# Two-layer transformer trunk with attention and product-key expert retrieval

A Trainium2 kernel in Tile, and a series of changes to it. Each change is traced through the code, then its result is given.

The kernel runs two layers over a one-block stream P and a two-block stream S. In `chain`, Python generators picked by `run_tasks` interleave modulation chunks, projections, attention, the output projection and the top-16 expert query of both streams; TensorE writes PSUM banks, which ScalarE and VectorE evacuate. `experts` then loops over 128 key chunks for S with split F32R matmuls into four `acc` banks, while those of P's 128 slots that `chain` has not yet stepped through are gathered by index through the `ugt` and `vgt` rings. Residual rows pass between phases through DRAM tiles in `st.x`, and P's normalised input for the next layer is prepared by `next_norm`. Semaphores and slot grants come from the tracked reads and writes of each tile, with a few scheduling-only edges added by `issue_after`.

## The inputs

The reference program's inputs, by name, type and shape:

~~~text
x_prompt: float32 [1, 128, 1024]
x_sample: float32 [1, 256, 1024]
cache_diff_k: float32 [1, 2, 128, 4, 2, 32]
cache_diff_v: float32 [1, 2, 128, 4, 64]
cache_gqa_k: float32 [1, 2, 128, 2, 64]
cache_gqa_v: float32 [1, 2, 128, 2, 64]
c: float32 [1, 1024]
c_ctx: float32 [1024]
ada_w: float32 [2, 1024, 6144]
ada_b: float32 [2, 6144]
norm1_g: float32 [2, 1024]
norm2_g: float32 [2, 1024]
w_in: float32 [2, 1024, 2048]
sgu_norm_g: float32 [2, 256]
sgu_w: float32 [2, 4, 128, 128]
sgu_b: float32 [2, 4, 128]
diff_lq1: float32 [2, 32]
diff_lk1: float32 [2, 32]
diff_lq2: float32 [2, 32]
diff_lk2: float32 [2, 32]
diff_subln_g: float32 [2, 64]
gqa_qnorm_g: float32 [2, 64]
gqa_knorm_g: float32 [2, 64]
w_out: float32 [2, 1024, 1024]
peer_wq: float32 [2, 1024, 1024]
peer_subkeys: float32 [2, 2, 128, 64]
peer_u: float32 [2, 16384, 1024]
peer_v: float32 [2, 16384, 1024]
final_g: float32 [1024]
~~~

## The kernel

This version passes the check below. Parts that the changes do not touch are left out, as marked.

~~~python
import math
from contextlib import ExitStack
import concourse.bass as bass
import concourse.tile as tile
from concourse import mybir
from concourse.masks import make_identity
from concourse._compat import with_exitstack
F32 = mybir.dt.float32
BF16 = mybir.dt.bfloat16
F16 = mybir.dt.float16
F32R = mybir.dt.float32r
I32 = mybir.dt.int32
U32 = mybir.dt.uint32
AF = mybir.ActivationFunctionType
ALU = mybir.AluOpType
AX = mybir.AxisListType
D = 1024
KC = D // 128
DEPTH = 2
PAST = 128
NKEYS = 128
PH = 8
TOPK = 16
NSLOT = PH * TOPK
EPS = 1e-6
NEG = -3.0e38
DSCALE = 32 ** -0.5
GSCALE = 64 ** -0.5
GSC = 16384.0
NRAW, NHL, NG, NUG, NVG = 4, 7, 5, 3, 3
EARLY, SLOT_COST, ADA_COST, P_START, S_START, P_RATE = (24, 20), 5.0, 12.0, (-4.0, 0.0), (8.0, 2.0), 1.0
CANDS = ((0, 1, 16, 0), (1, 1, 8, 16), (2, 2, 8, 24), (4, 4, 4, 40), (8, 8, 1, 56))
NROW = 256 + 64 + 64 + 64 + 4 * 32
POFF = 20000
EHEAD = (128, 128)
AFREE = 6
SPJ, SPQ = 1, 0
CN, CP, CA, CW, CQ, CT = 6.0, 2.0, 0.8, 9.0, 1.0, (2.0, 0.4, 2.0)
TICK, PTOFF = (0, 0), (1000, 0)
JOINT, JC = (0, 0), (16.0, 1.0, 5.0)
ADA0 = (30.0, 15.0, 300)
NEWT = (1, 0, 0)
EFREE = (0, 24)
AOFF, DOFF = 5000, 0
LEFT, LCOST = 0, 5.0
FIN, PFIN = (110, 110), (126, 126)
RW, RWP = 'tile', 'tile'
NA, AW, C0, AWID, PACE = (16, 16), 3.5, 0, 3, (0.42, 0.44)
SETS = ((), range(0, 16), range(0, 8), range(8, 16), range(0, 16, 2), range(0, 24, 3), range(0, 32, 4), range(0, 128, 8),
        range(0, 128, 5), range(48, 64), range(48, 64, 2), range(16, 18), range(16, 20), range(16, 24), range(16, 32, 2),
        range(48, 64, 4), range(16, 128, 6), range(16, 128, 12))
V4 = (0, 8, 16, 48, 50, 52, 54, 56, 58, 60, 62), (0, 6, 12, 18, 48, 50, 52, 54, 56, 58, 60, 62)
NACT = (1, 1)
PSET = ((), (1, 2, 1, 2, 2), (1, 2, 1, 3, 1), (1, 2, 2, 2, 1), (1, 1, 2, 2, 2))
ALT, TOUCH = (0, 0), (0, 0)
WR, S5, KB_, CPS, WIN, DPOS = (4, 4), (4, 5), (4, 5), 0, 0, 0
CPSETS = ((2, 3, 3), (1, 3, 4), (2, 4, 2), (1, 4, 3), (3, 3, 2))
LOFF, PLOW, PLATE, ADAS = 0, (-1, -1), 0, 0
SOFF, PS = 0, (0, 0)
GRP, DGELU = 4, 1
PEV, DGB, PK = (0, 0), 2, (1, 0)
NB, SHA = (24, 24), (0.45, 0.9)
TCK = dict(schedule_with_timeline_sim=True)
HOOK = []
class Follow:
    def __init__(self, eng):
        self.eng, self.last = eng, None
    def __getattr__(self, name):
        f = getattr(self.eng, name)
        def g(*a, **k):
            self.last = f(*a, **k)
            for h in HOOK:
                h(self.last)
            return self.last
        return g
class Stream:
    def __init__(self, name, nb, row, blk0, past):
        self.name, self.nb, self.row, self.blk0, self.past = name, nb, row, blk0, past
        self.T = nb * 128
        self.NK = nb + (1 if past else 0)
        self.KT = self.NK * 128
        self.next, self.hT = {}, None
@with_exitstack
def trunk_kernel(ctx, tc, xin, silu_c, wts, adab, ccol, crow, finalg, rope, ohc, io2, skt,
                 sgut, lkT, lv, ut, ug, vg, y, ck_d, cv_d, ck_g, cv_g):
    nc = tc.nc
    V, A, TE, SY, GP = nc.vector, nc.scalar, nc.tensor, nc.sync, nc.gpsimd
    cp = ctx.enter_context(tc.tile_pool(name="cp", bufs=1))
    pp = ctx.enter_context(tc.tile_pool(name="pp", bufs=1))
    sp = ctx.enter_context(tc.tile_pool(name="sp", bufs=2))
    gpool = ctx.enter_context(tc.tile_pool(name="gpool", bufs=1))
    sm = ctx.enter_context(tc.tile_pool(name="sm", bufs=4))
    dpool = ctx.enter_context(tc.tile_pool(name="dpool", bufs=2, space=bass.MemoryType.DRAM))
    V, TE, A, GP = Follow(V), Follow(TE), Follow(A), Follow(GP)
    cur = {}
    def bank(name, st=None):
        if st is not None and name + st.name in cur["tags"]:
            name += st.name
        tag, n = cur["tags"][name]
        return cur["psum"].tile([128, 512], F32, tag=tag, name=name, bufs=n)
    def psum_phase(es, name, tags):
        cur["psum"] = es.enter_context(tc.tile_pool(name=name, bufs=1, space=bass.MemoryType.PSUM, reuse_waits=RWP))
        cur["tags"] = {n: (t, k) for t, (k, names) in tags.items() for n in names}
    def evac(out, in_, scale=1.0):
        A.activation(out, in_, AF.Copy, scale=scale)
    ident = cp.tile([128, 128], F32, name="ident")
    make_identity(nc, ident)
    mhalf = cp.tile([128, 16], F32, name="mhalf")
    GP.memset(mhalf, -0.5)
    sT = cp.tile([128, KC, 32], F32, name="sT")
    SY.dma_start(sT, silu_c)
    A.activation(sT, sT, AF.Silu)
    rows16 = cp.tile([128, 2, 16, 16], F16, name="rows16")
    c15 = cp.tile([128, NSLOT], U32, name="c15")
    GP.memset(c15, 15)
    c1 = cp.tile([128, 8], U32, name="c1")
    GP.memset(c1, 1)
    ropet = cp.tile([128, 2, 96], F32, name="ropet")
    P = Stream("p", 1, 0, 0, False)
    S = Stream("s", 2, 1, 1, True)
    P.x = [xin[0]]
    S.x = [xin[1], xin[2]]
    def rstd_of(ss, n, width, newton=False):
        r = sm.tile([128, 8], F32, name="rstd")
        r = r[:, 0:width]
        V.tensor_scalar(r, ss, 1.0 / n, EPS, op0=ALU.mult, op1=ALU.add)
        if newton:
            i, t = sm.tile([128, 8], U32, name="rsqi")[:, 0:width], sm.tile([128, 8], F32, name="rsqt")[:, 0:width]
            V.tensor_tensor(i, r.bitcast(U32), c1[:, 0:width], op=ALU.logical_shift_right)
            V.tensor_scalar(i, i, -1.0, float(0x5f3759df), op0=ALU.mult, op1=ALU.add)
            yv = i.bitcast(F32)
            for _ in range(3):
                V.tensor_tensor(t, yv, yv, op=ALU.mult)
                V.scalar_tensor_tensor(t, t, -0.5, r, op0=ALU.mult, op1=ALU.mult)
                V.scalar_tensor_tensor(yv, t, 1.5, yv, op0=ALU.add, op1=ALU.mult)
            return yv
        GP.tensor_tensor(r, r, mhalf[:, 0:width], op=ALU.pow)
        return r
    def transposes(cols, st=None):
        pt = bank("pt", st)
        for i, c in enumerate(cols):
            TE.transpose(pt[:, i * 128:(i + 1) * 128], c, ident)
        return pt
    class Layer:
        pass
    def new_layer(l):
        L = Layer()
        L.l, L.have = l, set()
        L.lam_init = 0.8 - 0.6 * math.exp(-0.3 * l)
        L.modT = sp.tile([128, 4, KC, 2], F32, name="modT")
        L.cc = sp.tile([128, 20], F32, name="cc")
        A.dma_start(L.cc, ccol[l])
        L.grow = dpool.tile([2, 2, D], F32, name="grow")
        return L
    def ada_chunk(L, j, pieces):
        which, half = divmod(j, 2)
        L.have.add(j)
        ab = sm.tile([128, 128], F32, name="ab", bufs=2)
        A.dma_start(ab, adab[L.l, j])
        ps = bank("pada")
        k = 0
        for w in pieces:
            for kk in range(w.shape[1]):
                for q in range(4):
                    TE.matmul(ps[32 * q:32 * q + 32, 0:128], sT[:, k, :], w[:, kk, q * 128:(q + 1) * 128],
                              start=(k == 0), stop=(k == KC - 1), tile_position=(0, 32 * q))
                k += 1
        row = sm.tile([128, 128], F32, name="row", bufs=2)
        V.tensor_tensor(row, ps[:, 0:128], ab, op=ALU.add)
        if which in (2, 5):
            for r in range(2):
                SY.dma_start(L.grow[which // 3, r, half * 512:half * 512 + 512].rearrange("(q c) -> q c", q=4),
                             row.rearrange("(q r) c -> q r c", r=32)[:, r, :])
            return
        pt = transposes([row])
        pv = pt[:, 0:128].rearrange("p (q r) -> p q r", r=32)[:, :, 0:2]
        m = {0: 0, 1: 1, 3: 2, 4: 3}[which]
        dst = L.modT[:, m, half * 4:(half + 1) * 4, :]
        if m % 2:
            g = L.cc[:, (m // 2) * 8 + half * 4:(m // 2) * 8 + half * 4 + 4]
            V.scalar_tensor_tensor(dst, pv, 1.0, g[:, :, None].to_broadcast([128, 4, 2]), op0=ALU.add, op1=ALU.mult)
        else:
            V.tensor_copy(dst, pv)
    def gate_half(L, which, half, row, gb):
        src = L.grow[which, row:row + 1, half * 512:half * 512 + 512]
        A.dma_start(gb, src.to_broadcast([128, 512]))
    class Retrieval:
        LAG = GRP
        def __init__(self, l):
            self.l, self.n = l, 0
            self.dots, self.wgt = {}, {}
            self.acc = self.pe = None
            self.gelu = False
        def gather(self, table, s, name, bufs):
            t = gpool.tile([128, D], F32, name=name, bufs=bufs)
            GP.indirect_dma_start(out=t, out_offset=None, in_=table[self.l],
                                  in_offset=bass.IndirectOffsetOnAxis(ap=P.ei[:, s:s + 1], axis=0))
            return t
        def slot_u(self, s):
            t = self.gather(ug, s, "ugt", NUG)
            if s % GRP == 0:
                self.d = sm.tile([128, GRP], F32, name="dots")
            d, q = self.d, s % GRP
            V.scalar_tensor_tensor(t, t, 1.0, P.h2, op0=ALU.mult, op1=ALU.mult, accum_out=d[:, q:q + 1])
            if q == GRP - 1:
                z, gate = sm.tile([128, GRP], F32, name="gz"), P.gate[:, s + 1 - GRP:s + 1]
# ... lines 207 to 217 left out
        def slot_v(self, s):
            t = self.gather(vg, s, "vgt", NVG)
            w = self.wgt[s // GRP][:, s % GRP:s % GRP + 1]
            if self.pe:
                dg = self.pool.tile([128, 128], F32, name="dg", bufs=DGB)
# ... lines 223 to 228 left out
            if self.acc is None:
                self.acc = gpool.tile([128, D], F32, name="pacc")
                V.tensor_scalar(self.acc, t, w, None, op0=ALU.mult)
            else:
                V.scalar_tensor_tensor(self.acc, t, w, self.acc, op0=ALU.mult, op1=ALU.add)
        def step(self):
            if self.n < NSLOT:
                self.slot_u(self.n)
            if self.LAG <= self.n < NSLOT + self.LAG:
                self.slot_v(self.n - self.LAG)
            self.n += 1
        def upto(self, n):
            while self.n < n:
                self.step()
    def chain(L, early_ada, Ln, R0):
        l = L.l
        with ExitStack() as es:
            tp = es.enter_context(tc.tile_pool(name=f"tp{l}", bufs=1, reuse_waits=RW))
# ... lines 247 to 255 left out
            def s512(st, name, w=512):
                t = tp.tile([128, 512], F32, tag="s512" + st.name, name=name, bufs=S5[0] if st is P else S5[1])
                return t[:, 0:w]
            def keysw(st, name):
                return tp.tile([128, st.KT], F32, tag="keys" + st.name, name=name, bufs=KB_[1] if st.past else KB_[0])
            def load_x(st, b, eng=SY):
                t = tp.tile([128, D], F32, tag="x" + st.name, name="x", bufs=st.nb)
                eng.dma_start(t, st.x[b])
                st.xs[b] = t
            def wpiece(i, p, st, ll=l, ring=None):
                r = ring or st
                t = tp.tile([128, 1024], F32, tag="w" + r.name, name="w", bufs=WR[r.past])
                cur["w"] = SY.dma_start(t, wts[ll, i, :, p * 1024:(p + 1) * 1024]).ins
                return t
            def kpieces(i, st, ll=l, ring=None):
                return [wpiece(i, p, st, ll, ring).rearrange("p (k n) -> p k n", n=512) for p in range(4)]
            if TOUCH[l]:
                for tag, w, n in (("xs", 1024, 2), ("ws", 1024, 4), ("cr", NROW, 1), ("sgu", 512, 1), ("sk", 256, 1)):
                    tp.tile([128, w], F32, tag=tag, name=tag, bufs=n)
# ... lines 275 to 278 left out
            cr = tp.tile([128, NROW], F32, name="cr")
            sgu = tp.tile([128, 4, 128], F32, name="sgu")
            sk = tp.tile([128, 256], F32, name="sk")
            nlam = tp.tile([128, 1], F32, name="nlam")
            subg = tp.tile([128, 64], F32, name="subg")
            def params(eng):
# ... lines 285 to 291 left out
                pr = sm.tile([128, 2, 32], F32, name="pr", bufs=1)
                V.tensor_tensor(pr, lq[:, :, 0, :], lq[:, :, 1, :], op=ALU.mult)
                sl_ = sm.tile([128, 2], F32, name="sl")
# ... lines 295 to 307 left out
            def late_params():
                with tc.issue_after(cur["w"]):
                    params(SY)
                yield 0.0
            def ada(M, js, cost, free=12):
                for j in js:
                    while j >= free and not cur["queried"]:
                        yield 3
                    ada_chunk(M, j, kpieces(j, P, M.l, S if M.l == 0 and j in (1, 3) else P))
                    yield cost
            def need(*js):
                while not L.have.issuperset(js):
                    yield 1.0
            def normed_T(st, n, hT, blocks):
                yield from need(*range(6 * n, 6 * n + 4))
                for b in blocks:
                    xn = st.xs[b]
                    ss = sm.tile([128, 1], F32, name="ss")
                    A.activation(s512(st, "junk").bitcast(BF16), xn, AF.Square, accum_out=ss)
                    r = rstd_of(ss, D, 1, newton=NEWT[0] and st.past and n == 1 or NEWT[2])
                    if n == 0:
                        V.tensor_scalar(xn, xn, r, None, op0=ALU.mult)
                    else:
                        if b == 0:
                            xm = tp.tile([128, st.nb, D], F32, name="xm", tag="mixT" + st.name)
                        A.activation(xm[:, b], xn, AF.Copy, scale=r)
                        xn = xm[:, b]
                    for g in range(2):
                        pt = bank("pt", st)
                        for q in range(4):
                            k = g * 4 + q
                            TE.transpose(pt[:, q * 128:(q + 1) * 128], xn[:, k * 128:(k + 1) * 128], ident)
                        for q in range(4):
                            k = g * 4 + q
                            o = hT[:, k, b * 128:(b + 1) * 128]
                            i = pt[:, q * 128:(q + 1) * 128]
                            sca = L.modT[:, 2 * n + 1, k, st.row:st.row + 1]
                            shi = L.modT[:, 2 * n, k, st.row:st.row + 1]
                            if q % 2:
                                A.activation(o, i, AF.Identity, bias=shi, scale=sca)
                            else:
                                V.tensor_scalar(o, i, sca, shi, op0=ALU.mult, op1=ALU.add)
                    yield CN
            def mm_tok(i, rows, st, name="mm"):
# ... lines 352 to 374 left out
            def head_rstd(st, src, n):
                sq = s512(st, "sq", n * 64)
                A.activation(sq, src, AF.Square)
                ss = sm.tile([128, 8], F32, name="ssq")
                V.tensor_reduce(ss[:, 0:n], sq.rearrange("p (h d) -> p h d", d=64), axis=AX.X, op=ALU.add)
                return rstd_of(ss[:, 0:n], 64, n, newton=NEWT[1] and st.past and n == 4)
            def qknorm(st, ps, n, gain, out):
                r = head_rstd(st, ps, n)
                ov = out.rearrange("p (h d) -> p h d", d=64)
                pv = ps.rearrange("p (h d) -> p h d", d=64)
                V.tensor_tensor(ov, pv, r[:, :, None].to_broadcast([128, n, 64]), op=ALU.mult)
                V.tensor_tensor(ov, ov, gain[:, None, :].to_broadcast([128, n, 64]), op=ALU.mult)
            def alloc_mix(st):
                n = st.name
                st.dqT = tp.tile([128, 2, st.T], F32, name=f"dqT{n}")
                st.dkT = tp.tile([128, 2, st.KT], F32, name=f"dkT{n}")
                st.gqT = tp.tile([128, 4, st.T], F32, name=f"gqT{n}")
                st.gkT = tp.tile([128, st.KT], F32, name=f"gkT{n}")
                st.v = tp.tile([128, st.NK, 384], F32, name=f"v{n}")
                st.mixT = tp.tile([128, KC, st.T], F32, name=f"mixT{n}", tag=f"mixT{n}")
            def post0(st, b, ps):
# ... lines 396 to 398 left out
                ss = sm.tile([128, 1], F32, name="ss")
# ... lines 400 to 449 left out
            def softmax_exp(st, ps, e, sums):
                nm = sm.tile([128, 1], F32, name="nm")
                V.tensor_reduce(nm, ps[:, 0:st.KT], axis=AX.X, op=ALU.max, negate=True)
                A.activation(e, ps[:, 0:st.KT], AF.Exp, bias=nm, accum_out=sums)
            def wT_of(st, w):
                pt = transposes([w[:, k * 128:(k + 1) * 128] for k in range(st.NK)], st)
                wT = keysw(st, "wT")
                evac(wT[:, 0:st.KT], pt[:, 0:st.KT])
                return wT
            def diff_head(st, b, h, po):
                sl = slice(b * 128, (b + 1) * 128)
                es_ = []
                sums = sm.tile([128, 2], F32, name="sums")
# ... lines 463 to 499 left out
            def gqa_head(st, b, h, po):
# ... lines 501 to 506 left out
                sums = sm.tile([128, 2], F32, name="sums")
# ... lines 508 to 544 left out
            def spawn(g, at):
                tasks.append([at, len(tasks), g])
            def run_tasks():
                live = tasks
                while live:
                    t = min(live, key=lambda t: (t[0], t[1]))
                    cur["now"] = t[0]
                    cost = next(t[2], None)
                    if cost is None:
                        live.remove(t)
                    else:
                        t[0] += cost
            def wout(st, blocks):
                for b in blocks:
                    load_x(st, b)
                yield from need(4, 5)
                for half in range(2):
                    hs = slice(half * 512, (half + 1) * 512)
                    pss = mm_tok(16 + half, [(st.mixT, b) for b in blocks], st)
                    g = s512(st, "wo")
                    gate_half(L, 0, half, st.row, g)
                    yield CW * st.nb
                    for b, ps in zip(blocks, pss):
                        t = s512(st, "wo")
                        V.tensor_tensor(t, ps, g, op=ALU.mult)
                        V.tensor_tensor(st.xs[b][:, hs], st.xs[b][:, hs], t, op=ALU.add)
                for b in blocks:
                    xd = dpool.tile([128, D], F32, name=f"x1{st.name}{b}")
                    SY.dma_start(xd, st.xs[b])
                    st.x[b] = xd
            def peer_q(st, h2T, qT):
                if st.past and SPQ:
                    wk = split_ring()
                for h in range(PH):
# ... lines 579 to 592 left out
                    evac(qT[:, h, :], ps[:, 0:st.T])
            def top16(src, sv, si, tmp):
                V.max(sv[:, 0:8], src)
                V.max_index(si[:, 0:8], sv[:, 0:8], src)
                V.match_replace(tmp, sv[:, 0:8], src, NEG)
                V.max(sv[:, 8:16], tmp)
                V.max_index(si[:, 8:16], sv[:, 8:16], tmp)
            def peer_topk(st, b, qT, gscale):
                alt = "01"[st.past if ALT[l] else st.past and b == 0]
                sv = tp.tile([128, PH, 2, 16], F32, name="sv", tag="sv" + alt)
                si = tp.tile([128, PH, 2, 16], U32, name="si", tag="si" + alt)
                ts_ = tp.tile([128, PH, 16], F32, name="ts", tag="ts" + alt)
                ti = tp.tile([128, PH, 16], U32, name="ti", tag="ti" + alt)
# ... lines 606 to 621 left out
                gate = tp.tile([128, PH, 16], F32, name="gate", tag="gate" + alt) if st.past else pp.tile([128, PH, 16], F32, name="gateP")
                V.tensor_tensor(gate, ts_, ts_[:, :, 0:1].to_broadcast([128, PH, 16]), op=ALU.subtract)
                A.activation(gate, gate, AF.Exp)
                gs = sm.tile([128, PH], F32, name="gs")
# ... lines 626 to 633 left out
                V.tensor_scalar(sh, pf, 56.0, 2.0, op0=ALU.is_ge, op1=ALU.mult)
                V.scalar_tensor_tensor(sh, pf, 40.0, sh, op0=ALU.is_ge, op1=ALU.add)
                shi = s512(st, "shi", 128).bitcast(U32)
                V.scalar_tensor_tensor(shi, pf, 16.0, sh, op0=ALU.is_ge, op1=ALU.add)
                V.tensor_tensor(shi, c15, shi, op=ALU.logical_shift_right)
                V.tensor_tensor(shi, pos, shi, op=ALU.bitwise_and)
                key = s512(st, "key", 128).bitcast(F16).rearrange("p (x n) -> p x n", x=2)
                V.tensor_copy(key[:, 0], pf)
                V.tensor_copy(key[:, 1], shi)
                val = s512(st, "val", 128).bitcast(F16).rearrange("p (h x a) -> p h x a", h=PH, x=2)
                V.tensor_copy(val, si)
                V.tensor_tensor(val[:, :, 0, 1:16], si[:, :, 0, 1:16], si[:, :, 0, 0:15], op=ALU.subtract)
                v2 = s512(st, "v2", 256).bitcast(F16).rearrange("p (x g a h d) -> p x g a h d", x=2, g=2, a=16, h=4)
                for x in range(2):
                    for g in range(2):
                        A.activation(v2[:, x, g], val[:, 4 * g:4 * g + 4, x].rearrange("p h a -> p a h")[:, :, :, None]
                                     .to_broadcast([128, 16, 4, 2]), AF.Copy)
                eo = tp.tile([128, 2, NSLOT], F32, name="eo", tag="eo" + alt)
                for x in range(2):
                    for h0 in (0, 4):
                        eq = s512(st, "eq").bitcast(F16).rearrange("p (a n) -> p a n", a=16)
                        eqv = eq.rearrange("p a (h j) -> p a h j", h=4)
                        V.tensor_tensor(eqv, key[:, x, None, h0 * 16:h0 * 16 + 64].rearrange("p o (h j) -> p o h j", h=4)
                                        .to_broadcast([128, 16, 4, 16]),
                                        rows16[:, x, :, None, :].to_broadcast([128, 16, 4, 16]),
                                        op=ALU.is_equal if x else ALU.is_ge)
                        eq2 = eq.rearrange("p a (h j d) -> p (a h) j d", h=4, d=2)
                        V.tensor_tensor(eq2, eq2, v2[:, x, h0 // 4].rearrange("p a h d -> p (a h) d")[:, :, None, :]
                                        .to_broadcast([128, 64, 8, 2]), op=ALU.mult)
                        for w in (8, 4, 2):
                            V.tensor_tensor(eq[:, 0:w], eq[:, 0:w], eq[:, w:2 * w], op=ALU.add)
                        V.tensor_tensor(eo[:, x, h0 * 16:h0 * 16 + 64], eq[:, 0], eq[:, 1], op=ALU.add)
                yield CT[2]
                return gate.rearrange("p a b -> p (a b)"), eo
            R = Retrieval(l)
            cur["queried"] = False
            posts = (post0, post1, post2, post3)
            def stream(st):
                yield from head(st)
                if st.past and SPJ:
                    hl, wk = split_h(st), split_ring()
                for i, post in enumerate(posts):
# ... lines 676 to 684 left out
            def split_ring():
                return pp.tile([128, 4, 1024], F32R, name="wk", tag="G4")
            def split_w(wk, n, w):
                wh, wl = wk[:, 2 * (n % 2)], wk[:, 2 * (n % 2) + 1]
                A.activation(wh, w, AF.Copy)
                V.tensor_tensor(wl, w, wh.bitcast(F32), op=ALU.subtract)
                return wh, wl
            def split_h(st):
                if st is P:
                    hi = pp.tile([128, KC, st.T], F32R, name="hhp", tag="h2")
                    lo = tp.tile([128, KC, st.T], F32R, name="hlp", tag="xp", bufs=1)
                else:
                    hi = pp.tile([128, KC, st.T], F32R, name="hh", tag="hh")
                    lo = pp.tile([128, KC, st.T], F32R, name="hl", tag="hl")
# ... lines 699 to 733 left out
            def head(st):
                if not st.past and R0 is not None and LEFT:
                    while R0.n < NSLOT + R0.LAG:
                        yield 1.0
                    for half in range(2):
                        hs = slice(half * 512, (half + 1) * 512)
                        gb = s512(st, "gb")
                        gate_half(R0.L, 1, half, st.row, gb)
                        V.tensor_tensor(gb, R0.acc[:, hs], gb, op=ALU.mult)
                        V.tensor_tensor(st.xs[0][:, hs], st.xs[0][:, hs], gb, op=ALU.add)
                    xd = dpool.tile([128, D], F32, name="x2p")
                    SY.dma_start(xd, st.xs[0])
                    st.x[0] = xd
                elif st.next:
                    st.xs, st.next = st.next, {}
                else:
                    st.xs = {}
                    for b in range(st.nb):
                        load_x(st, b)
                if not st.past:
                    alloc_mix(st)
                    if st.hT is not None:
                        return
                hp = pp if st.past else tp
                st.hT = hp.tile([128, KC, st.T], F32, name=f"hT{st.name}")
                yield from normed_T(st, 0, st.hT, range(st.nb))
            def rest(st):
                hp = pp if st.past else tp
                st.h2T = hp.tile([128, KC, st.T], F32, name=f"hT{st.name}")
                if st.past:
                    st.hh = pp.tile([128, KC, st.T], F32R, name="hh", tag="hh")
                    st.hl = pp.tile([128, KC, st.T], F32R, name="hl", tag="hl")
                    st.i12 = pp.tile([128, 2, st.T], F16, name="i12")
                    st.gg = pp.tile([128, 2, st.T], F16, name="gg")
                blocks = range(st.nb)
                yield from attention(st, blocks)
                yield from wout(st, blocks)
                yield from normed_T(st, 1, st.h2T, blocks)
                if st.past:
                    cur["normed"] = V.last.ins
                if st.past:
                    for b in blocks:
                        sl = slice(b * 128, (b + 1) * 128)
                        A.activation(st.hh[:, :, sl], st.h2T[:, :, sl], AF.Copy)
                        V.tensor_tensor(st.hl[:, :, sl], st.h2T[:, :, sl], st.hh.bitcast(F32)[:, :, sl], op=ALU.subtract)
                qT = tp.tile([128, PH, st.T], F32, name="qT", tag="mixT" + st.name)
                yield from peer_q(st, st.h2T, qT)
                if st.past:
                    cur["queried"] = True
                    if TICK[l]:
                        tick = sm.tile([128, 1], F32, name="tick", bufs=1)
                        GP.tensor_copy(tick, qT[:, TICK[l] - 1, 0:1])
                        cur["tick"] = GP.last.ins
                    spawn(lower(ahead(), AOFF), cur["now"])
                    if Ln is not None and ADAS:
                        spawn(lower(ada(Ln, range(12), ADA_COST, AFREE), DOFF), cur["now"])
                if not st.past:
                    st.h2 = pp.tile([128, D], F32, name="h2", tag="h2")
                    for g in range(2):
                        pt = transposes([st.h2T[:, g * 4 + q, :] for q in range(4)], st)
                        evac(st.h2[:, g * 512:(g + 1) * 512], pt)
                    box = []
                    yield from lower(result(peer_topk(st, 0, qT, 0.5), box), PTOFF[l])
                    st.gate, eo = box[0]
                    ef = tp.tile([128, NSLOT], F32, name="ef")
                    V.scalar_tensor_tensor(ef, eo[:, 0], float(NKEYS), eo[:, 1], op0=ALU.mult, op1=ALU.add)
                    st.ei = pp.tile([128, NSLOT], I32, name="ei")
                    V.tensor_copy(st.ei, ef)
                    spawn(early(), cur["now"])
                    if Ln is not None and not ADAS:
                        spawn(lower(ada(Ln, range(12), ADA_COST, AFREE), DOFF), cur["now"])
                    return
                for b in blocks:
                    sl = slice(b * 128, (b + 1) * 128)
                    gate, eo = yield from peer_topk(st, b, qT[:, :, sl], GSC)
                    pt = transposes([eo[:, 0], eo[:, 1], gate], st)
                    V.tensor_copy(st.i12[:, :, sl], pt[:, 0:256].rearrange("p (a t) -> p a t", a=2))
                    V.tensor_copy(st.gg[:, 0, sl], pt[:, 256:384])
                    V.tensor_tensor(st.gg[:, 1, sl], pt[:, 256:384], st.gg[:, 0, sl], op=ALU.subtract)
            def ahead():
                for c in range(0, NA[l], 2):
                    ps = bank("mm", S)
                    for j in range(2):
                        t = tp.tile([128, 1024], F32, tag="ws", name="w", bufs=WR[1])
# ... lines 818 to 821 left out
                    if c == 0:
                        S.act = pp.tile([128, 16, S.T], F32, name="act", tag="G4")
                    A.activation(S.act[:, c:c + 2, :], ps.rearrange("p (j t) -> p j t", j=2), AF.Gelu_apprx_tanh)
                    yield AW * 2
            def lower(g, offset):
                while True:
                    with tc.high_priority(offset=-offset):
                        cost = next(g, None)
                    if cost is None:
                        return
                    yield cost
            def result(g, box):
                box.append((yield from g))
            def slower(g, rate):
                for cost in g:
                    yield cost / rate
            def early():
                while R.n < EARLY[l]:
                    while not cur["queried"] and R.n >= EFREE[l]:
                        yield 3
                    if cur["queried"] and PEV[l] and R.pe is None and R.n < EARLY[l] - R.LAG:
                        R.pool, R.pe, R.first, R.stop = tp, [bank("pe"), bank("pe")], True, EARLY[l] - R.LAG - 1
                    with ExitStack() as order:
                        if R.n >= EHEAD[l]:
                            order.enter_context(tc.issue_after(cur["normed"]))
                        with tc.high_priority(offset=-POFF):
                            R.step()
                    yield SLOT_COST
                if R.pe is not None:
                    with tc.high_priority(offset=-POFF):
                        new = R.acc is None
                        if new:
                            R.acc = gpool.tile([128, D], F32, name="pacc")
                        for half, ps in enumerate(R.pe):
                            hs = slice(half * 512, (half + 1) * 512)
                            if new:
                                evac(R.acc[:, hs], ps)
                            else:
                                V.tensor_tensor(R.acc[:, hs], R.acc[:, hs], ps, op=ALU.add)
# ... lines 861 to 868 left out
            def left():
                R0.gelu = False
                while R0.n < NSLOT + R0.LAG:
                    R0.step()
                    yield LCOST
# ... lines 874 to 884 left out
    def experts(L, R, Ln):
        l = L.l
        last = l == DEPTH - 1
        with ExitStack() as es:
            bp = es.enter_context(tc.tile_pool(name=f"bp{l}", bufs=1, reuse_waits=RW))
            psum_phase(es, f"pb{l}", {"pG": (2, ("pG", "pada", "pt")), "pP": (2, ("pP",)), "acc": (4, ("acc",))})
            ohio = bp.tile([128, 128], F16, name="ohio")
            SY.dma_start(ohio, io2)
            i12 = bp.tile([128, 2, S.T, 2], F16, name="i12d")
            V.tensor_copy(i12, S.i12[:, :, :, None].to_broadcast([128, 2, S.T, 2]))
            gg = bp.tile([128, S.T, 2, 2], F16, name="ggd")
            for x in range(2):
                V.tensor_copy(gg[:, :, x], S.gg[:, x, :, None].to_broadcast([128, S.T, 2]))
            def raw(src):
                t = bp.tile([128, 1024], F32, tag="raw", name="raw", bufs=NRAW)
                SY.dma_start(t, src)
                return t
            def split(src):
                hi = bp.tile([128, 1024], F32R, tag="hl", name="hi", bufs=NHL)
                A.activation(hi, src, AF.Copy)
                lo = bp.tile([128, 1024], F32R, tag="hl", name="lo", bufs=NHL)
                V.tensor_tensor(lo, src, hi.bitcast(F32), op=ALU.subtract)
                return hi, lo
            G = {}
            def g_tile(i):
                tag = f"G{i % 5}"
                return (pp if tag == "G4" else bp).tile([128, 16, S.T], F32, tag=tag, name="G")
            def g_chunk(half, t0):
# ... lines 913 to 917 left out
                o2 = bp.tile([128, 16, 128], F16, tag="hl", name="o2", bufs=NHL)
                V.tensor_tensor(o2.rearrange("p t (k d) -> p t k d", d=2), keys[:, None].to_broadcast([128, 16, 64, 2]),
                                i12[:, 1, ts_, None, :].to_broadcast([128, 16, 64, 2]), op=ALU.is_equal)
                o1 = bp.tile([128, 16, 64], F16, name="o1")
# ... lines 922 to 924 left out
                rr = bp.tile([128, 16, 2, 64], F16, tag="hl", name="rr", bufs=NHL)
# ... lines 926 to 939 left out
            def upass(c, us):
                G2 = G[c // 16][:, c % 16:c % 16 + 2, :]
                if c < NA[l]:
                    W = S.act[:, c:c + 2, :]
                elif c < NB[l]:
                    W = act2[:, c - NA[l]:c - NA[l] + 2, :]
                else:
# ... lines 947 to 953 left out
                    W = bp.tile([128, 2, S.T], F32, name="W")
# ... lines 955 to 958 left out
                if whl[0] is None:
                    whl[0] = pp.tile([128, 2, 2, 2, S.T], F32R, name="whl", tag="hTs")
# ... lines 961 to 964 left out
            def vpass(c, w, v, tbs=(0, 1)):
                j = c % 2
                ops = [(w[0], v[0])] if len(v) == 1 else [(w[0], v[0]), (w[0], v[1]), (w[1], v[0])]
                for tb in tbs:
                    for n, (a, b) in enumerate(ops):
                        for half in range(2):
                            TE.matmul(acc[tb * 2 + half], a[:, j, tb * 128:(tb + 1) * 128], b[:, half * 512:(half + 1) * 512],
                                      start=(c == 0 and n == 0), stop=(c == NKEYS - 1 and n == len(ops) - 1))
            whl = [None]
            act2 = bp.tile([128, NB[l] - NA[l], S.T], F32, name="act2")
# ... lines 975 to 996 left out
            halves = (slice(0, 512), slice(512, 1024))
            def updated(x2, x, g, acc2):
                for hs, xh, gh, ah in zip(halves, x, g, acc2):
                    V.tensor_tensor(x2[:, hs], ah, gh, op=ALU.mult)
                    V.tensor_tensor(x2[:, hs], x2[:, hs], xh, op=ALU.add)
            def normed_out(st, b, x, out):
                ss = sm.tile([128, 1], F32, name="ss")
                A.activation(out, x, AF.Square, accum_out=ss)
                r = rstd_of(ss, D, 1)
                V.scalar_tensor_tensor(out, x, r, fin["fg"], op0=ALU.mult, op1=ALU.mult)
                SY.dma_start(y[st.blk0 + b], out)
            fin = {}
            def next_norm(x):
                ss = sm.tile([128, 1], F32, name="ss")
                P.hT = gpool.tile([128, KC, 128], F32, name="hTn", tag="pacc")
                A.activation(P.hT.rearrange("p k t -> p (k t)"), x, AF.Square, accum_out=ss)
                r = rstd_of(ss, D, 1, newton=True)
                V.tensor_scalar(x, x, r, None, op0=ALU.mult)
                for g in range(2):
                    pt = transposes([x[:, k * 128:(k + 1) * 128] for k in range(4 * g, 4 * g + 4)])
                    for q in range(4):
                        k = g * 4 + q
                        sca, shi = Ln.modT[:, 1, k, 0:1], Ln.modT[:, 0, k, 0:1]
                        i = pt[:, q * 128:(q + 1) * 128]
                        if q % 2:
                            A.activation(P.hT[:, k, :], i, AF.Identity, bias=shi, scale=sca)
                        else:
                            V.tensor_scalar(P.hT[:, k, :], i, sca, shi, op0=ALU.mult, op1=ALU.add)
            def finish(c):
                late_p = not last and LEFT
                if c == FIN[l]:
                    sp, sq = (g_tile(i).rearrange("p a t -> p (a t)").rearrange("p (n d) -> p n d", d=D) for i in (8, 9))
                    for i, n in enumerate(("xs0", "xs1", "gs")):
                        fin[n] = [sq[:, i, hs] for hs in halves]
                    fin["xp0"] = [sp[:, 0, hs] for hs in halves]
                    fin["gp"] = [sp[:, 1, hs] for hs in halves]
                    fin["fg"], fin["out"] = sp[:, 2], [sp[:, 3], sp[:, 0]]
                    for st in (P, S):
                        if st is P and late_p:
                            continue
                        for b in range(st.nb):
                            for hs, t in zip(halves, fin[f"x{st.name}{b}"]):
                                A.dma_start(t, st.x[b][:, hs])
                        for half, t in enumerate(fin["g" + st.name]):
                            gate_half(L, 1, half, st.row, t)
                    if last:
                        A.dma_start(fin["fg"], finalg.to_broadcast([128, D]))
                if c == PFIN[l] and not late_p:
                    st, accs = P, [[R.acc[:, hs] for hs in halves]]
                elif c == NKEYS:
                    st, accs = S, [acc[0:2], acc[2:4]]
                else:
                    return
                if st is S:
                    t = pp.tile([128, 2, D], F32, name="x2s", tag="hh")
                    x2 = [t[:, 0], t[:, 1]]
                else:
                    x2 = [R.acc if last else pp.tile([128, D], F32, name="x2p", tag="h2")]
                for b in range(st.nb):
                    updated(x2[b], fin[f"x{st.name}{b}"], fin["g" + st.name], accs[b])
                    if last:
                        normed_out(st, b, x2[b], fin["out"][b])
                        continue
                    xd = dpool.tile([128, D], F32, name=f"x2{st.name}{b}")
                    GP.dma_start(xd, x2[b])
                    st.x[b], st.next[b] = xd, x2[b]
                    if st is P:
                        next_norm(x2[b])
            def dense_loop():
                prev = []
                def load_u(c):
                    return split(raw(ut[l, c])) if c >= NB[l] else None
                def load_v(c):
                    v = raw(vg[l][c * 128:(c + 1) * 128, :])
                    return (v,) if c - c % 2 in V4[l] else split(v)
                def vpair():
                    pc, pw = prev.pop()
                    for c in (pc, pc + 1):
                        vpass(c, pw, load_v(c))
                        yield c
                share = [SHA[0] if c < NB[l] else SHA[1] if 48 <= c < 64 else 1.0 if c < PFIN[l] else 0.0 for c in range(NKEYS)]
                def slots(c):
                    goal = NSLOT + R.LAG - (0 if last else LEFT)
                    part = sum(share[:c + 1]) / sum(share)
                    with tc.issue_after(V.last.ins):
                        R.upto(min(goal, EARLY[l] + math.ceil((goal - EARLY[l]) * part - 1e-6)))
                for c in range(0, NKEYS, 2):
                    w = upass(c, [load_u(c), load_u(c + 1)])
                    late = vpair() if prev else iter(())
                    for j in range(2):
                        next(late, None)
                        if 48 <= c < 64:
                            g_chunk(1, (c + j - 48) * 16)
                        slots(c + j)
                        finish(c + j)
                    prev.append((c, w))
                pc, pw = prev.pop()
                vs = [load_v(pc), load_v(pc + 1)]
                for tb in range(2):
                    for j in range(2):
                        vpass(pc + j, pw, vs[j], (tb,))
                finish(NKEYS)
            dense_loop()
    L, R = new_layer(0), None
    for l in range(DEPTH):
        Ln = new_layer(l + 1) if l + 1 < DEPTH else None
        R = chain(L, l == 0, Ln, R)
        R.L = L
        experts(L, R, Ln)
        L = Ln
def _layout(inputs):
# ... lines 1108 to 1114 left out
    def chunks(w):
        n = w.shape[-1] // 512
        return w.reshape(DEPTH, KC, 128, n, 512).transpose(0, 3, 2, 1, 4).reshape(DEPTH, n, 128, KC * 512)
# ... lines 1118 to 1132 left out
    for dim in (32, 64):
        row = np.repeat(np.arange(4, dtype=f32), 64)
        colp = np.tile(np.arange(64, dtype=f32), 4)
# ... lines 1136 to 1160 left out
_OUTS = [("y", (3, 128, D)), ("ck_d", (DEPTH, 128, 256)), ("cv_d", (DEPTH, 128, 256)),
         ("ck_g", (DEPTH, 128, 128)), ("cv_g", (DEPTH, 128, 128))]
def kernel(**inputs):
# ... lines 1164 to 1167 left out
    for name, arr in _layout(inputs).items():
        arrays[f"in_{name}"] = arr
        t = nc.dram_tensor(f"in_{name}", arr.shape, mybir.dt.from_np(arr.dtype), kind="ExternalInput").ap()
# ... lines 1171 to 1173 left out
    for name, shape in _OUTS:
        args[name] = nc.dram_tensor(f"out_{name}", shape, F32, kind="ExternalOutput").ap()
# ... lines 1176 to 1183 left out
~~~

## The check

Each version is built for the chip and then run in the instruction-level simulator with its race detector on. The run must end, and the outputs must be finite and agree with the reference within bounds. A version can fail by a data race (a PSUM bank conflict among them), a semaphore race, a deadlock, NaN or inf, wrong values, a read of memory that it has not written, or a refusal by the build. The simulator fills memory that was never written with NaN and refuses most reads of bytes that still belong to an earlier tile. Tile gives a tile its slot at its first write; tiles of one tag take their slots in the order in which the code first writes them, while other ready work may be reordered; a deadlock over slots is found when the kernel is built.

## Change 1, to the kernel above

~~~diff
--- before.py
+++ after.py
@@ -34,7 +34,7 @@
 POFF = 20000
 EHEAD = (128, 128)
 AFREE = 6
-SPJ, SPQ = 1, 0
+SPJ, SPQ = 0, 0
 CN, CP, CA, CW, CQ, CT = 6.0, 2.0, 0.8, 9.0, 1.0, (2.0, 0.4, 2.0)
 TICK, PTOFF = (0, 0), (1000, 0)
 JOINT, JC = (0, 0), (16.0, 1.0, 5.0)
@@ -150,7 +150,7 @@
         L.modT = sp.tile([128, 4, KC, 2], F32, name="modT")
         L.cc = sp.tile([128, 20], F32, name="cc")
         A.dma_start(L.cc, ccol[l])
-        L.grow = dpool.tile([2, 2, D], F32, name="grow")
+        L.grow = dpool.tile([2, 2, 128, 128], F32, name="grow")
         return L
     def ada_chunk(L, j, pieces):
         which, half = divmod(j, 2)
@@ -168,9 +168,7 @@
         row = sm.tile([128, 128], F32, name="row", bufs=2)
         V.tensor_tensor(row, ps[:, 0:128], ab, op=ALU.add)
         if which in (2, 5):
-            for r in range(2):
-                SY.dma_start(L.grow[which // 3, r, half * 512:half * 512 + 512].rearrange("(q c) -> q c", q=4),
-                             row.rearrange("(q r) c -> q r c", r=32)[:, r, :])
+            SY.dma_start(L.grow[which // 3, half], row)
             return
         pt = transposes([row])
         pv = pt[:, 0:128].rearrange("p (q r) -> p q r", r=32)[:, :, 0:2]
@@ -182,8 +180,11 @@
         else:
             V.tensor_copy(dst, pv)
     def gate_half(L, which, half, row, gb):
-        src = L.grow[which, row:row + 1, half * 512:half * 512 + 512]
-        A.dma_start(gb, src.to_broadcast([128, 512]))
+        src = L.grow[which, half].rearrange("(q r) c -> q r c", r=32)[:, row, :]
+        A.dma_start(gb.rearrange("p (q c) -> p q c", q=4), src[None].to_broadcast([128, 4, 128]))
+    def gate_rows(L, which, row, gb):
+        src = L.grow[which].rearrange("h (q r) c -> h q r c", r=32)[:, :, row, :]
+        A.dma_start(gb.rearrange("p (h q c) -> p h q c", h=2, q=4), src[None].to_broadcast([128, 2, 4, 128]))
     class Retrieval:
         LAG = GRP
         def __init__(self, l):
@@ -325,18 +326,13 @@
                     ss = sm.tile([128, 1], F32, name="ss")
                     A.activation(s512(st, "junk").bitcast(BF16), xn, AF.Square, accum_out=ss)
                     r = rstd_of(ss, D, 1, newton=NEWT[0] and st.past and n == 1 or NEWT[2])
-                    if n == 0:
-                        V.tensor_scalar(xn, xn, r, None, op0=ALU.mult)
-                    else:
-                        if b == 0:
-                            xm = tp.tile([128, st.nb, D], F32, name="xm", tag="mixT" + st.name)
-                        A.activation(xm[:, b], xn, AF.Copy, scale=r)
-                        xn = xm[:, b]
+                    dr = s512(st, "dr", 128)
+                    A.activation(dr, ident, AF.Copy, scale=r)
                     for g in range(2):
                         pt = bank("pt", st)
                         for q in range(4):
                             k = g * 4 + q
-                            TE.transpose(pt[:, q * 128:(q + 1) * 128], xn[:, k * 128:(k + 1) * 128], ident)
+                            TE.matmul(pt[:, q * 128:(q + 1) * 128], xn[:, k * 128:(k + 1) * 128], dr, start=True, stop=True)
                         for q in range(4):
                             k = g * 4 + q
                             o = hT[:, k, b * 128:(b + 1) * 128]
~~~

The change sets `SPJ` to 0, stores whole `row` tiles in a reshaped `L.grow` read by `gate_half`, and makes `normed_T` normalise by multiplying with a scaled identity `dr`. Two things are to be checked: whether `gate_half` reads each gate value from where `ada_chunk` stored it, and whether the matmul with `dr` gives every token in `pt` its own factor `r` while `xn` stays unscaled.

`ada_chunk` fills every partition of `row`: quarter q covers partitions 32q to 32q + 31, so stream r's channel half*512 + q*128 + c sits at partition 32q + r, column c. `SY.dma_start(L.grow[which // 3, half], row)` keeps that layout. `gate_half` splits the 128 rows as `"(q r) c -> q r c"` with r=32, picks `row`, and puts run q at columns q*128 + c of `gb`. Each value reaches its own channel, and `need(4, 5)` puts both stores ahead of the reads in `wout`.

`dr` is `ident` with partition p scaled by r[p]. The matmul sums xn[p, m] * dr[p, n] over p, leaving xn[n, m] * r[n], so token n gets its own factor. Four `start=True` matmuls share one bank; the Trainium skill (PSUM — Partial Sum Buffer) says such a start clears written-bits, not data, and their columns are disjoint. `xn` is only read, by the Square and eight matmuls. With `SPJ` at 0, `if st.past and SPJ:` makes no split tiles.

Verdict: it passes the check.

Result: the version passed the check.

## Change 2, on top of change 1

~~~diff
--- before.py
+++ after.py
@@ -27,12 +27,12 @@
 DSCALE = 32 ** -0.5
 GSCALE = 64 ** -0.5
 GSC = 16384.0
-NRAW, NHL, NG, NUG, NVG = 4, 7, 5, 3, 3
+NRAW, NHL, NG, NUG, NVG = 4, 8, 5, 2, 3
 EARLY, SLOT_COST, ADA_COST, P_START, S_START, P_RATE = (24, 20), 5.0, 12.0, (-4.0, 0.0), (8.0, 2.0), 1.0
 CANDS = ((0, 1, 16, 0), (1, 1, 8, 16), (2, 2, 8, 24), (4, 4, 4, 40), (8, 8, 1, 56))
 NROW = 256 + 64 + 64 + 64 + 4 * 32
 POFF = 20000
-EHEAD = (128, 128)
+EHEAD = (6, 6)
 AFREE = 6
 SPJ, SPQ = 0, 0
 CN, CP, CA, CW, CQ, CT = 6.0, 2.0, 0.8, 9.0, 1.0, (2.0, 0.4, 2.0)
@@ -53,7 +53,7 @@
 NACT = (1, 1)
 PSET = ((), (1, 2, 1, 2, 2), (1, 2, 1, 3, 1), (1, 2, 2, 2, 1), (1, 1, 2, 2, 2))
 ALT, TOUCH = (0, 0), (0, 0)
-WR, S5, KB_, CPS, WIN, DPOS = (4, 4), (4, 5), (4, 5), 0, 0, 0
+WR, S5, KB_, CPS, WIN, DPOS = (4, 4), (4, 6), (4, 6), 0, 0, 0
 CPSETS = ((2, 3, 3), (1, 3, 4), (2, 4, 2), (1, 4, 3), (3, 3, 2))
 LOFF, PLOW, PLATE, ADAS = 0, (-1, -1), 0, 0
 SOFF, PS = 0, (0, 0)
@@ -552,7 +552,8 @@
                         t[0] += cost
             def wout(st, blocks):
                 for b in blocks:
-                    load_x(st, b)
+                    if b not in st.xs:
+                        load_x(st, b)
                 yield from need(4, 5)
                 for half in range(2):
                     hs = slice(half * 512, (half + 1) * 512)
@@ -647,15 +648,15 @@
                 eo = tp.tile([128, 2, NSLOT], F32, name="eo", tag="eo" + alt)
                 for x in range(2):
                     for h0 in (0, 4):
+                        hs = slice(h0, h0 + 4)
                         eq = s512(st, "eq").bitcast(F16).rearrange("p (a n) -> p a n", a=16)
                         eqv = eq.rearrange("p a (h j) -> p a h j", h=4)
                         V.tensor_tensor(eqv, key[:, x, None, h0 * 16:h0 * 16 + 64].rearrange("p o (h j) -> p o h j", h=4)
                                         .to_broadcast([128, 16, 4, 16]),
                                         rows16[:, x, :, None, :].to_broadcast([128, 16, 4, 16]),
                                         op=ALU.is_equal if x else ALU.is_ge)
-                        eq2 = eq.rearrange("p a (h j d) -> p (a h) j d", h=4, d=2)
-                        V.tensor_tensor(eq2, eq2, v2[:, x, h0 // 4].rearrange("p a h d -> p (a h) d")[:, :, None, :]
-                                        .to_broadcast([128, 64, 8, 2]), op=ALU.mult)
+                        V.tensor_tensor(eqv, eqv, val[:, hs, x].rearrange("p h a -> p a h")[:, :, :, None]
+                                        .to_broadcast([128, 16, 4, 16]), op=ALU.mult)
                         for w in (8, 4, 2):
                             V.tensor_tensor(eq[:, 0:w], eq[:, 0:w], eq[:, w:2 * w], op=ALU.add)
                         V.tensor_tensor(eo[:, x, h0 * 16:h0 * 16 + 64], eq[:, 0], eq[:, 1], op=ALU.add)
~~~

The change resizes several rings, lowers `EHEAD` to 6, reloads in `wout` only blocks missing from `st.xs`, and multiplies `eqv` by a broadcast of `val`. Two things are to be checked: whether `cur["normed"]` names a valid instruction whenever `early` passes it to `issue_after`, and whether every tile kept in `st.xs`, in both layers and streams, still holds the unscaled residual when `wout` adds to it.

`early` passes `cur["normed"]` once `R.n` reaches 6. In layer 0 `EFREE[0]` is 0, so it yields until `cur["queried"]`, which S's `rest` sets after `cur["normed"] = V.last.ins`. In layer 1 `EFREE[1]` is 24 against `EARLY[1]` of 20, so it never waits for `cur["queried"]` there, but `cur` is created once and still holds layer 0's entry. The instruction always exists and was traced earlier.

`normed_T` only reads `xn`, so both streams in layer 0, and S in layer 1, keep raw rows in `st.xs`. P in layer 1 differs. `finish` copies `x2[b]` to `xd`, sets `st.next[b]` to the tile and calls `next_norm(x2[b])`, whose `V.tensor_scalar(x, x, r, None, op0=ALU.mult)` scales that same tile in place. `head` makes it `P.xs[0]`. In `wout`, `if b not in st.xs` is false for block 0, so the raw copy behind `st.x[0]` is not loaded and the gated attention output is added to a normalised row. That sum becomes the new `st.x[0]`, and `finish` carries it into `y[0]`: P's output has the wrong residual.

Verdict: it gives wrong values.

Result: the version gave wrong values.

~~~text
output 0 (1, 128, 1024): relative error 8.385e-01 (under 2e-2 is asked for); farthest at (0, 16, 415): -84.74166870117188 for 1172.2928466796875
output 1 (1, 256, 1024): relative error 4.956e-05 (under 2e-2 is asked for); farthest at (0, 14, 895): 400.9649963378906 for 400.6742248535156
output 2 (1, 2, 128, 4, 2, 32): relative error 5.909e-06 (under 2e-2 is asked for); farthest at (0, 1, 47, 3, 1, 26): 5.547401428222656 for 5.548040390014648
output 3 (1, 2, 128, 4, 64): relative error 5.897e-06 (under 2e-2 is asked for); farthest at (0, 1, 47, 0, 34): -3.8052351474761963 for -3.804641008377075
output 4 (1, 2, 128, 2, 64): relative error 5.835e-06 (under 2e-2 is asked for); farthest at (0, 1, 47, 0, 4): -21.88019561767578 for -21.878164291381836
[cut]
~~~

## Change 3, on top of change 1

~~~diff
--- before.py
+++ after.py
@@ -27,12 +27,11 @@
 DSCALE = 32 ** -0.5
 GSCALE = 64 ** -0.5
 GSC = 16384.0
-NRAW, NHL, NG, NUG, NVG = 4, 7, 5, 3, 3
+NRAW, NHL, NG, NUG, NVG = 4, 8, 5, 2, 3
 EARLY, SLOT_COST, ADA_COST, P_START, S_START, P_RATE = (24, 20), 5.0, 12.0, (-4.0, 0.0), (8.0, 2.0), 1.0
 CANDS = ((0, 1, 16, 0), (1, 1, 8, 16), (2, 2, 8, 24), (4, 4, 4, 40), (8, 8, 1, 56))
 NROW = 256 + 64 + 64 + 64 + 4 * 32
 POFF = 20000
-EHEAD = (128, 128)
 AFREE = 6
 SPJ, SPQ = 0, 0
 CN, CP, CA, CW, CQ, CT = 6.0, 2.0, 0.8, 9.0, 1.0, (2.0, 0.4, 2.0)
@@ -53,7 +52,7 @@
 NACT = (1, 1)
 PSET = ((), (1, 2, 1, 2, 2), (1, 2, 1, 3, 1), (1, 2, 2, 2, 1), (1, 1, 2, 2, 2))
 ALT, TOUCH = (0, 0), (0, 0)
-WR, S5, KB_, CPS, WIN, DPOS = (4, 4), (4, 5), (4, 5), 0, 0, 0
+WR, S5, KB_, CPS, WIN, DPOS = (4, 4), (4, 6), (4, 6), 0, 0, 0
 CPSETS = ((2, 3, 3), (1, 3, 4), (2, 4, 2), (1, 4, 3), (3, 3, 2))
 LOFF, PLOW, PLATE, ADAS = 0, (-1, -1), 0, 0
 SOFF, PS = 0, (0, 0)
@@ -326,13 +325,9 @@
                     ss = sm.tile([128, 1], F32, name="ss")
                     A.activation(s512(st, "junk").bitcast(BF16), xn, AF.Square, accum_out=ss)
                     r = rstd_of(ss, D, 1, newton=NEWT[0] and st.past and n == 1 or NEWT[2])
-                    dr = s512(st, "dr", 128)
-                    A.activation(dr, ident, AF.Copy, scale=r)
+                    V.tensor_scalar(xn, xn, r, None, op0=ALU.mult)
                     for g in range(2):
-                        pt = bank("pt", st)
-                        for q in range(4):
-                            k = g * 4 + q
-                            TE.matmul(pt[:, q * 128:(q + 1) * 128], xn[:, k * 128:(k + 1) * 128], dr, start=True, stop=True)
+                        pt = transposes([xn[:, k * 128:(k + 1) * 128] for k in range(4 * g, 4 * g + 4)], st)
                         for q in range(4):
                             k = g * 4 + q
                             o = hT[:, k, b * 128:(b + 1) * 128]
@@ -639,23 +634,18 @@
                 val = s512(st, "val", 128).bitcast(F16).rearrange("p (h x a) -> p h x a", h=PH, x=2)
                 V.tensor_copy(val, si)
                 V.tensor_tensor(val[:, :, 0, 1:16], si[:, :, 0, 1:16], si[:, :, 0, 0:15], op=ALU.subtract)
-                v2 = s512(st, "v2", 256).bitcast(F16).rearrange("p (x g a h d) -> p x g a h d", x=2, g=2, a=16, h=4)
-                for x in range(2):
-                    for g in range(2):
-                        A.activation(v2[:, x, g], val[:, 4 * g:4 * g + 4, x].rearrange("p h a -> p a h")[:, :, :, None]
-                                     .to_broadcast([128, 16, 4, 2]), AF.Copy)
                 eo = tp.tile([128, 2, NSLOT], F32, name="eo", tag="eo" + alt)
                 for x in range(2):
                     for h0 in (0, 4):
+                        hs = slice(h0, h0 + 4)
                         eq = s512(st, "eq").bitcast(F16).rearrange("p (a n) -> p a n", a=16)
                         eqv = eq.rearrange("p a (h j) -> p a h j", h=4)
                         V.tensor_tensor(eqv, key[:, x, None, h0 * 16:h0 * 16 + 64].rearrange("p o (h j) -> p o h j", h=4)
                                         .to_broadcast([128, 16, 4, 16]),
                                         rows16[:, x, :, None, :].to_broadcast([128, 16, 4, 16]),
                                         op=ALU.is_equal if x else ALU.is_ge)
-                        eq2 = eq.rearrange("p a (h j d) -> p (a h) j d", h=4, d=2)
-                        V.tensor_tensor(eq2, eq2, v2[:, x, h0 // 4].rearrange("p a h d -> p (a h) d")[:, :, None, :]
-                                        .to_broadcast([128, 64, 8, 2]), op=ALU.mult)
+                        V.tensor_tensor(eqv, eqv, val[:, hs, x].rearrange("p h a -> p a h")[:, :, :, None]
+                                        .to_broadcast([128, 16, 4, 16]), op=ALU.mult)
                         for w in (8, 4, 2):
                             V.tensor_tensor(eq[:, 0:w], eq[:, 0:w], eq[:, w:2 * w], op=ALU.add)
                         V.tensor_tensor(eo[:, x, h0 * 16:h0 * 16 + 64], eq[:, 0], eq[:, 1], op=ALU.add)
@@ -766,8 +756,6 @@
                 yield from wout(st, blocks)
                 yield from normed_T(st, 1, st.h2T, blocks)
                 if st.past:
-                    cur["normed"] = V.last.ins
-                if st.past:
                     for b in blocks:
                         sl = slice(b * 128, (b + 1) * 128)
                         A.activation(st.hh[:, :, sl], st.h2T[:, :, sl], AF.Copy)
@@ -837,11 +825,8 @@
                         yield 3
                     if cur["queried"] and PEV[l] and R.pe is None and R.n < EARLY[l] - R.LAG:
                         R.pool, R.pe, R.first, R.stop = tp, [bank("pe"), bank("pe")], True, EARLY[l] - R.LAG - 1
-                    with ExitStack() as order:
-                        if R.n >= EHEAD[l]:
-                            order.enter_context(tc.issue_after(cur["normed"]))
-                        with tc.high_priority(offset=-POFF):
-                            R.step()
+                    with tc.high_priority(offset=-POFF):
+                        R.step()
                     yield SLOT_COST
                 if R.pe is not None:
                     with tc.high_priority(offset=-POFF):
~~~

The change scales `xn` in place and transposes it in `normed_T`, drops `v2` for a broadcast of `val`, removes the `EHEAD` ordering, and resizes several rings. Two things are to be checked: whether every later use of the residual takes it from `st.x` instead of the overwritten `st.xs`, and whether the `val` view gives each element of `eqv` the multiplier that `v2` gave.

`V.tensor_scalar(xn, xn, r, None, op0=ALU.mult)` overwrites the tile in `st.xs[b]` on both calls of `normed_T`. After the first, `wout` runs `load_x(st, b)` for every block, refilling `st.xs[b]` from `st.x[b]`. Before the second, `wout` has stored the sum with `SY.dma_start(xd, st.xs[b])` and set `st.x[b] = xd`; the in-place write follows that DMA's read as a tracked dependency. `finish` loads the residual from `st.x[b]`, and it copies `x2[b]` to DRAM before `next_norm` scales P's tile. No residual is taken from a scaled tile.

`v2[:, x, g]` held val[4g + h, x, a] at (a, h), twice along d, and `eq2` spread it over 8 values of j, which is 16 columns per head. The new view takes heads `h0` to `h0 + 3`, reorders to a, h, and repeats 16 times, so element (a, h, j) has the same F16 multiplier.

`EARLY` is at most 24, below the old `EHEAD` of 128, so the dropped edge was never entered. Per partition, `tp` gains 2048 + 1536 bytes in `chain`, one more `hl` tile takes 4096 in `experts`, and `ugt` loses 4096 in both.

Verdict: it passes the check.

Result: the version passed the check.

## Change 4, on top of change 1

~~~diff
--- before.py
+++ after.py
@@ -27,12 +27,12 @@
 DSCALE = 32 ** -0.5
 GSCALE = 64 ** -0.5
 GSC = 16384.0
-NRAW, NHL, NG, NUG, NVG = 4, 7, 5, 3, 3
+NRAW, NHL, NG, NUG, NVG = 4, 8, 5, 2, 3
 EARLY, SLOT_COST, ADA_COST, P_START, S_START, P_RATE = (24, 20), 5.0, 12.0, (-4.0, 0.0), (8.0, 2.0), 1.0
 CANDS = ((0, 1, 16, 0), (1, 1, 8, 16), (2, 2, 8, 24), (4, 4, 4, 40), (8, 8, 1, 56))
 NROW = 256 + 64 + 64 + 64 + 4 * 32
 POFF = 20000
-EHEAD = (128, 128)
+EHEAD = (6, 6)
 AFREE = 6
 SPJ, SPQ = 0, 0
 CN, CP, CA, CW, CQ, CT = 6.0, 2.0, 0.8, 9.0, 1.0, (2.0, 0.4, 2.0)
@@ -53,7 +53,7 @@
 NACT = (1, 1)
 PSET = ((), (1, 2, 1, 2, 2), (1, 2, 1, 3, 1), (1, 2, 2, 2, 1), (1, 1, 2, 2, 2))
 ALT, TOUCH = (0, 0), (0, 0)
-WR, S5, KB_, CPS, WIN, DPOS = (4, 4), (4, 5), (4, 5), 0, 0, 0
+WR, S5, KB_, CPS, WIN, DPOS = (4, 4), (4, 6), (4, 6), 0, 0, 0
 CPSETS = ((2, 3, 3), (1, 3, 4), (2, 4, 2), (1, 4, 3), (3, 3, 2))
 LOFF, PLOW, PLATE, ADAS = 0, (-1, -1), 0, 0
 SOFF, PS = 0, (0, 0)
@@ -639,23 +639,18 @@
                 val = s512(st, "val", 128).bitcast(F16).rearrange("p (h x a) -> p h x a", h=PH, x=2)
                 V.tensor_copy(val, si)
                 V.tensor_tensor(val[:, :, 0, 1:16], si[:, :, 0, 1:16], si[:, :, 0, 0:15], op=ALU.subtract)
-                v2 = s512(st, "v2", 256).bitcast(F16).rearrange("p (x g a h d) -> p x g a h d", x=2, g=2, a=16, h=4)
-                for x in range(2):
-                    for g in range(2):
-                        A.activation(v2[:, x, g], val[:, 4 * g:4 * g + 4, x].rearrange("p h a -> p a h")[:, :, :, None]
-                                     .to_broadcast([128, 16, 4, 2]), AF.Copy)
                 eo = tp.tile([128, 2, NSLOT], F32, name="eo", tag="eo" + alt)
                 for x in range(2):
                     for h0 in (0, 4):
+                        hs = slice(h0, h0 + 4)
                         eq = s512(st, "eq").bitcast(F16).rearrange("p (a n) -> p a n", a=16)
                         eqv = eq.rearrange("p a (h j) -> p a h j", h=4)
                         V.tensor_tensor(eqv, key[:, x, None, h0 * 16:h0 * 16 + 64].rearrange("p o (h j) -> p o h j", h=4)
                                         .to_broadcast([128, 16, 4, 16]),
                                         rows16[:, x, :, None, :].to_broadcast([128, 16, 4, 16]),
                                         op=ALU.is_equal if x else ALU.is_ge)
-                        eq2 = eq.rearrange("p a (h j d) -> p (a h) j d", h=4, d=2)
-                        V.tensor_tensor(eq2, eq2, v2[:, x, h0 // 4].rearrange("p a h d -> p (a h) d")[:, :, None, :]
-                                        .to_broadcast([128, 64, 8, 2]), op=ALU.mult)
+                        V.tensor_tensor(eqv, eqv, val[:, hs, x].rearrange("p h a -> p a h")[:, :, :, None]
+                                        .to_broadcast([128, 16, 4, 16]), op=ALU.mult)
                         for w in (8, 4, 2):
                             V.tensor_tensor(eq[:, 0:w], eq[:, 0:w], eq[:, w:2 * w], op=ALU.add)
                         V.tensor_tensor(eo[:, x, h0 * 16:h0 * 16 + 64], eq[:, 0], eq[:, 1], op=ALU.add)
~~~

The change replaces `v2` with a direct broadcast of `val`, lowers `EHEAD` to 6, enlarges the `hl`, `s512` and `keys` rings, and cuts `NUG` to 2. Two things are to be checked: whether the `val` view matches `eqv` in head and candidate order, and whether `cur["normed"]` is set, and can be waited on without a cycle, whenever `early` uses it.

`eqv` is indexed (a, h, j) with four heads and 16 candidates per head. `val[:, hs, x]` takes heads `h0` to `h0 + 3`, the rearrange gives (a, h), and the broadcast repeats each value over 16 candidates. The removed `v2` held the same F16 value at (a, h), doubled along d and spread over 8 values of j. Element (a, h, j) is multiplied by val[h0 + h, x, a] in both forms.

In layer 0 `EFREE[0]` is 0, so `early` yields until `cur["queried"]`, set in S's `rest` after `cur["normed"] = V.last.ins`. In layer 1 `EARLY[1]` of 20 stays below `EFREE[1]` of 24, so no step waits for `cur["queried"]`, yet `cur` lives across layers and the key is present. The named instruction was always traced before the steps that refer to it, so the edge points backwards. It is the last VectorE instruction traced when S's `normed_T` returns, possibly another task's, but tiles of one tag are first written in code order, so a delayed step takes no slot that this earlier instruction still waits for.

For space, the chain trades 4096 bytes of `ugt` for 2048 + 1536, and the experts phase trades 4096 for 4096.

Verdict: it passes the check.

Result: the version passed the check.

## Change 5, on top of change 4

~~~diff
--- before.py
+++ after.py
@@ -32,7 +32,7 @@
 CANDS = ((0, 1, 16, 0), (1, 1, 8, 16), (2, 2, 8, 24), (4, 4, 4, 40), (8, 8, 1, 56))
 NROW = 256 + 64 + 64 + 64 + 4 * 32
 POFF = 20000
-EHEAD = (6, 6)
+EHEAD = (128, 128)
 AFREE = 6
 SPJ, SPQ = 0, 0
 CN, CP, CA, CW, CQ, CT = 6.0, 2.0, 0.8, 9.0, 1.0, (2.0, 0.4, 2.0)
~~~

The change raises `EHEAD` from 6 to 128 in both layers, so that `early` no longer enters `issue_after(cur["normed"])` for any of its steps. Two things are to be checked: whether every dependency of the early `R.step` instructions is carried by their tiles without that edge, and whether the `ugt` and `vgt` slots, with `NUG` at 2, can still be granted without a deadlock.

`early` steps only while `R.n < EARLY[l]`, so `R.n` is at most 23 and `if R.n >= EHEAD[l]` is false throughout. The edge from `issue_after` was a scheduling order on VectorE and carried no data. What a step reads is in tiles: `gather` indexes with `P.ei`, `slot_u` multiplies by `P.h2`, and the gating reads `P.gate`. `rest` writes all three for P before `spawn(early(), cur["now"])`, so every step is traced after its producers and waits through their tracked writes. Removing the edge removes no needed order.

Each step gathers one `ugt` tile, and one `V.scalar_tensor_tensor` in the same step consumes it, leaving its sum in `dots`. That reader needs no later `ugt` tile, so two slots alternate freely. `slot_v(s)` runs at step s + 4 and needs `self.wgt[s // GRP]`, whose group ends at step 4 * (s // 4) + 3, which is earlier than s + 4. A `vgt` tile is consumed by one update of `self.acc`, again without a later tile of its ring. Neither ring can close a circle of waits.

Verdict: it passes the check.

Result: the version passed the check.

## Change 6, on top of change 3

~~~diff
--- before.py
+++ after.py
@@ -987,22 +987,6 @@
                 V.scalar_tensor_tensor(out, x, r, fin["fg"], op0=ALU.mult, op1=ALU.mult)
                 SY.dma_start(y[st.blk0 + b], out)
             fin = {}
-            def next_norm(x):
-                ss = sm.tile([128, 1], F32, name="ss")
-                P.hT = gpool.tile([128, KC, 128], F32, name="hTn", tag="pacc")
-                A.activation(P.hT.rearrange("p k t -> p (k t)"), x, AF.Square, accum_out=ss)
-                r = rstd_of(ss, D, 1, newton=True)
-                V.tensor_scalar(x, x, r, None, op0=ALU.mult)
-                for g in range(2):
-                    pt = transposes([x[:, k * 128:(k + 1) * 128] for k in range(4 * g, 4 * g + 4)])
-                    for q in range(4):
-                        k = g * 4 + q
-                        sca, shi = Ln.modT[:, 1, k, 0:1], Ln.modT[:, 0, k, 0:1]
-                        i = pt[:, q * 128:(q + 1) * 128]
-                        if q % 2:
-                            A.activation(P.hT[:, k, :], i, AF.Identity, bias=shi, scale=sca)
-                        else:
-                            V.tensor_scalar(P.hT[:, k, :], i, sca, shi, op0=ALU.mult, op1=ALU.add)
             def finish(c):
                 late_p = not last and LEFT
                 if c == FIN[l]:
@@ -1041,12 +1025,10 @@
                     xd = dpool.tile([128, D], F32, name=f"x2{st.name}{b}")
                     GP.dma_start(xd, x2[b])
                     st.x[b], st.next[b] = xd, x2[b]
-                    if st is P:
-                        next_norm(x2[b])
             def dense_loop():
                 prev = []
                 def load_u(c):
-                    return split(raw(ut[l, c])) if c >= NB[l] else None
+                    return split(raw(ut[l, c])) if c >= NA[l] else None
                 def load_v(c):
                     v = raw(vg[l][c * 128:(c + 1) * 128, :])
                     return (v,) if c - c % 2 in V4[l] else split(v)
~~~

The change removes `next_norm` and its call in `finish`, and makes `load_u` load and split chunks from `NA[l]` instead of `NB[l]`. Two things are to be checked: whether the extra `raw` and `hl` tiles for chunks 16 to 23 can be written and released without blocking their rings, and whether the `P.hT` that `head` leaves for the second layer is live and holds that layer's normalised input.

`load_u` now splits chunks 16 to 23, where `upass` takes `W` from `act2` under `elif c < NB[l]`. Each such chunk writes one `raw` tile, read by the two instructions of `split`, and two `hl` tiles with no reader in that branch. Their release waits on nothing later, so the 4 `raw` and 8 `hl` slots keep turning.

Without `next_norm`, only `head` puts a tile in `P.hT`: one of tag `hTp` in `tp0`, one slot. In layer 1 `head` finds `st.hT is not None` and returns, so P's projections read layer 0's tile, and its release waits for them. Layer 0's `rest` needs that slot for `st.h2T`. P's `normed_T` fills `pt` banks that only the evacuations into `h2T` can free; S's `wT_of` and `ada_chunk` draw on `pt` too and stop. S then never feeds `pb0`, whose 2 + 2 + 4 banks are all of PSUM, so layer 1's projections get no bank, and the circle closes.

The tile would also hold layer 0's input, a wrong value, but the slot circle is met first, at the build.

Verdict: it deadlocks.

Result: the version deadlocked.

~~~text
DeadlockException: Deadlock detected!
Tile w_2651 (needed by I-2652, InstDMACopy from kernel.py::268) is waiting for a slot of tag 'ws' of pool 'tp0' (bufs=4); all of that tag's slots are held by w_2523, w_2525, w_2527, w_2529.
Tile sc_1656 (needed by I-1657, InstMatmult from kernel.py::70) is waiting for a slot of tag 'sc' (without tag= or offset=, a tile's tag is its name) of pool 'pc0' (bufs=3); all of that tag's slots are held by sc_1613, sc_1632, sc_1650.
Tile w_1619 (needed by I-1620, InstDMACopy from kernel.py::268) is waiting for a slot of tag 'wp' of pool 'tp0' (bufs=4); all of that tag's slots are held by w_1549, w_1567, w_1585, w_1600.
[cut]
~~~
